# A change to a kernel

A Trainium2 kernel in Tile. Each change is traced through the code before it is run; then its result is given, and at the end why.

## The inputs

From the reference program:

~~~python
D_MODEL = 1024
BATCH = 1
SEQ = 256
DEPTH = 1
GRID_W = 64
CTX_LEN = 256
HEAD_DIM = 64
ATT_HEADS = 8
ATT_KV_HEADS = 2
ATT_GROUPS = ATT_HEADS // ATT_KV_HEADS
ATT_DIM = ATT_HEADS * HEAD_DIM
KV_DIM = ATT_KV_HEADS * HEAD_DIM
WINDOW = 128
BLOCK = 128
ROPE_BASE = 10000.0
ATT_SCALE = HEAD_DIM ** -0.5
NEG_INF = -1e30
RWKV_HEADS = 8
RWKV_DIM = RWKV_HEADS * HEAD_DIM
DECAY_LORA = 64
ICL_LORA = 64
GATE_LORA = 128
GN_EPS = 64e-5
N_EXPERTS = 32
TOP_K = 4
D_EXPERT = D_MODEL
SWIGLU_LIMIT = 7.0
SWIGLU_ALPHA = 1.702
MOE_BLOCK = 128
RMS_EPS = 1e-6
ATT_COLS = ATT_DIM + 2 * KV_DIM
RWKV_SIZES = (RWKV_DIM, RWKV_DIM, RWKV_DIM, DECAY_LORA, DECAY_LORA, ICL_LORA, ICL_LORA, GATE_LORA)
RWKV_COLS = sum(RWKV_SIZES)
RWKV_OFFSETS = tuple(int(o) for o in np.cumsum(RWKV_SIZES)[:-1])
GATE_COLS = 2 * D_MODEL
PROJ_COLS = ATT_COLS + RWKV_COLS + GATE_COLS
F32 = jnp.float32
kernel_name = 'hybrid_gqa_rwkv7_moe_diffusion_layer'
~~~

The reference program's inputs, by name, type and shape:

~~~text
x: float32 [1, 256, 1024]
c: float32 [1, 1024]
ctx: float32 [1, 256, 1024]
c_ctx: float32 [1024]
w_ada: float32 [1, 1024, 6144]
b_ada: float32 [1, 6144]
g_pre_mix: float32 [1, 1024]
g_post_mix: float32 [1, 1024]
g_pre_ffn: float32 [1, 1024]
g_post_ffn: float32 [1, 1024]
w_in: float32 [1, 1024, 4736]
b_in: float32 [1, 4736]
mu_prev: float32 [1, 1920]
mu_next: float32 [1, 1920]
att_sinks: float32 [1, 8]
w0_f: float32 [1, 512]
w0_b: float32 [1, 512]
w2_f: float32 [1, 64, 512]
w2_b: float32 [1, 64, 512]
a0_f: float32 [1, 512]
a0_b: float32 [1, 512]
a2_f: float32 [1, 64, 512]
a2_b: float32 [1, 64, 512]
g2: float32 [1, 128, 512]
k_k: float32 [1, 512]
k_a: float32 [1, 512]
r_k: float32 [1, 8, 64]
ln_x_w: float32 [1, 512]
ln_x_b: float32 [1, 512]
w_up_att: float32 [1, 512, 1024]
w_up_rwkv: float32 [1, 512, 1024]
w_out: float32 [1, 1024, 1024]
w_router: float32 [1, 1024, 32]
b_router: float32 [1, 32]
w_gate_up: float32 [1, 32, 1024, 2048]
b_gate_up: float32 [1, 32, 2048]
w_down: float32 [1, 32, 1024, 1024]
b_down: float32 [1, 32, 1024]
~~~

## The kernel

This version passes the check below. Parts that the changes do not touch are left out, as marked.

~~~python
import math
from contextlib import ExitStack
import concourse.bass as bass
import concourse.tile as tile
from concourse import mybir
from concourse._compat import with_exitstack
F32 = mybir.dt.float32
I32 = mybir.dt.int32
AF = mybir.ActivationFunctionType
ALU = mybir.AluOpType
PSUM = bass.MemoryType.PSUM
AX = mybir.AxisListType
D = 1024
T = 256
NE = 32
# ... lines 16 to 22 left out
SLOT = 64
SPILL = True
K0, WL, AL, R0, V0, GL, KA, VA, Q0, G0 = 0, 4, 5, 6, 10, 14, 15, 16, 17, 22
NT_IN = 38
_PC = {}
def _layout():
    o = 0
    for name, n in (("c", 16), ("bada", 16), ("gpre", 8), ("rb", 15), ("mup", 15), ("mun", 15),
                    ("qb", 4), ("kb", 1), ("w0", 8), ("a0", 8), ("kk", 4), ("ka", 4), ("rk", 4),
                    ("lnw", 4), ("lnb", 4), ("gb", 16)):
# ... lines 33 to 35 left out
NPC = _layout()
CO = {}
def _clayout():
    o = 0
    for name, n in (("bones", 128), ("cen", 128), ("rot", 128), ("cos", 256), ("sin", 256),
                    ("am0", 128), ("am1", 128), ("sm0", 128), ("sm1", 128), ("scan", 512)):
# ... lines 42 to 48 stand in the diff
NCO = _clayout()
@with_exitstack
def kernel_body(ctx: ExitStack, tc: tile.TileContext, A, out, dbg=None, stop=None):
    nc = tc.nc
    PE, V, S, G = nc.tensor, nc.vector, nc.scalar, nc.gpsimd
    dma = nc.sync.dma_start
    def mm(o, lhsT, rhs, start=True, stop=True):
        PE.matmul(o, lhsT, rhs, start=start, stop=stop)
    def show(name, ap):
        if dbg is not None and name in dbg:
            dma(dbg[name], ap)
    psum = ctx.enter_context(tc.tile_pool(name="psum", bufs=1, space=PSUM))
    heap = ctx.enter_context(tc.tile_pool(name="heap", bufs=1))
    work = ctx.enter_context(tc.tile_pool(name="work", bufs=1))
    keep = ctx.enter_context(tc.tile_pool(name="keep", bufs=1))
    dram = ctx.enter_context(tc.tile_pool(name="dram", bufs=1, space=bass.MemoryType.DRAM))
    banks = {"pm": 4, "pf": 2, "pa": 2}
    works = {"wz": 4, "we": 5}
    def view(t, shape, p0=0):
        n = 1
        for d in shape[1:]:
            n *= d
        v = t[p0:p0 + shape[0], 0:n]
        if len(shape) == 3:
            v = v.rearrange("p (a b) -> p a b", b=shape[2])
        elif len(shape) == 4:
            v = v.rearrange("p (a b c) -> p a b c", b=shape[2], c=shape[3])
        return v
    def bank(tag, shape=(128, 512)):
        return view(psum.tile([128, 512], F32, tag=tag, name=tag, bufs=banks[tag]), shape)
    def U(slot, name, shape=(128, 2048)):
        return view(heap.tile([128, 2048], F32, tag="u" + slot, name=name), shape)
    def W(tag, name, shape):
        return view(work.tile([128, 520], F32, tag=tag, name=name, bufs=works[tag]), shape)
    def small(name, n, bufs=2):
        return work.tile([128, n], F32, tag=name, name=name, bufs=bufs)
    cst2 = keep.tile([128, NCO - 2048], F32, name="cst2")
    pc = keep.tile([128, NPC], F32, name="pc")
    dma(pc, A["pcol"])
    dma(cst2, A["cst"][:, 2048:])
    xin = []
    for i in range(2):
        t = U(("a3", "a4")[i], "xin", (128, 2, D))
# ... lines 92 to 101 stand in the diff
        t = cst
        if o >= 2048:
            t, o = cst2, o - 2048
        return t[:, o + a:o + (n if b is None else b)]
    def P(name, i=0, n=None):
        o, m = _PC[name]
        return pc[:, o + i:o + i + (1 if n is None else n)]
    ident = C("ident")
    silu = keep.tile([128, 8, 2], F32, name="silu")
    cT = keep.tile([128, 8, 32], F32, name="cT")
    G.memset(cT, 0.0)
    cv = P("c", 0, 16).rearrange("p (k r) -> p k r", r=2)
    S.activation(silu, cv, AF.Tanh, scale=0.5)
    V.tensor_scalar(silu, silu, 1.0, 0.5, op0=ALU.add, op1=ALU.mult)
# ... lines 116 to 119 left out
        S.activation(junk, src, AF.Square, accum_out=ss)
# ... lines 121 to 124 left out
    hTs = [U(f"h{i}", f"hT{i}", (128, 4, 512)) for i in range(2)]
    def hT(k):
        return hTs[k // 4][:, k % 4, :]
    for i in range(4):
        rs = rms_scale(xin[i], "a5")
        V.tensor_scalar(xin[i], xin[i], rs, None, op0=ALU.mult)
    for k in range(8):
        tp = bank("pm", (128, 4, 128))
        for i in range(4):
            PE.transpose(tp[:, i, :], xin[i][:, k * 128:(k + 1) * 128], ident)
        if k % 2:
# ... lines 136 to 187 stand in the diff
    V.tensor_tensor(c0, P("mup", 0, 15), P("mun", 0, 15), op=ALU.add)
    V.tensor_scalar(c0, c0, -1.0, 1.0, op0=ALU.mult, op1=ALU.add)
    V.tensor_tensor(bc0, P("rb", 0, 15), c0, op=ALU.mult)
    V.tensor_scalar(hw0, P("w0", 0, 8), 0.5, None, op0=ALU.mult)
    V.tensor_scalar(ha0, P("a0", 0, 8), 0.5, None, op0=ALU.mult)
    V.tensor_scalar(hka, P("ka", 0, 4), 0.5, None, op0=ALU.mult)
    V.tensor_scalar(oka, P("ka", 0, 4), -0.5, 1.0, op0=ALU.mult, op1=ALU.add)
    V.tensor_scalar(nkkc, P("kk", 0, 4), -1.0, None, op0=ALU.mult)
    V.tensor_scalar(qb8, P("qb", 0, 4), ATT_SCALE, None, op0=ALU.mult)
    hgb = keep.tile([128, 16], F32, name="hgb")
    V.tensor_scalar(hgb, P("gb", 0, 16), 0.5, None, op0=ALU.mult)
    sinks = keep.tile([128, 8], F32, name="sinks")
    dma(sinks, A["sinks"].partition_broadcast(128))
    bvr = keep.tile([128, 128], F32, name="bvr")
    dma(bvr, A["bv"].partition_broadcast(128))
# ... lines 203 to 209 stand in the diff
        u = W("wz", "zu", (128, 512))
        psv = ps.rearrange("p (s t) -> p s t", t=256)
        uv = u[:, 0:n].rearrange("p (s t) -> p s t", t=256)
        S.activation(zp[:, 0:ns, 1:257], psv, AF.Identity, bias=P("rb", ti))
        S.activation(uv, psv, AF.Identity, bias=bc0[:, ti:ti + 1], scale=c0[:, ti:ti + 1])
        V.scalar_tensor_tensor(uv, zp[:, 0:ns, 0:256], P("mup", ti), uv, op0=ALU.mult, op1=ALU.add)
        V.scalar_tensor_tensor(dst.rearrange("p (s t) -> p s t", t=256), zp[:, 0:ns, 2:258], P("mun", ti), uv,
                               op0=ALU.mult, op1=ALU.add)
    kf, nkk = U("a3", "kf", (128, 4, 512)), U("a4", "nkk", (128, 4, 512))
    misc = U("a2", "thal", (128, 4, 512))
    th, al, gl = misc[:, 0], misc[:, 1], misc[:, 2, 0:256]
    rks = U("a5", "rks", (128, 2, 4, 256))
    rf, ksum = rks[:, 0], rks[:, 1]
    vf = U("a6", "vf", (128, 4, 512))
    for j in range(4):
        shifted(K0 + j, 512, kf[:, j])
    for j in range(4):
        sq = W("wz", "sq", (128, 512))
        S.activation(sq, kf[:, j], AF.Square, scale=P("kk", j))
        ps = bank("pm")
        mm(ps, C("bones"), sq)
        S.activation(nkk[:, j], ps, AF.Sqrt)
    shifted(WL, 512, th)
    shifted(AL, 512, al)
    S.activation(th, th, AF.Tanh)
    for j in range(4):
# ... lines 236 to 241 stand in the diff
    bkt0 = [U(f"b{d}", f"bkt0{d}", (128, 8, 4, 64)) for d in range(2)]
    dr_ch = dram.tile([2, 4, 128, 4, 448], F32, name="drch")
    dr_m = [dram.tile([2, 64, 8, 4, 64], F32, name=f"dm{s}") for s in range(2)]
    nfeat = [0]
    def chunks(t):
        return t.rearrange("p (c t) -> p c t", t=64)
    def feat(j, d):
        dp = slice(d * 64, d * 64 + 64)
# ... lines 250 to 256 left out
        ps = bank("pm")
        mm(ps, lora[dp, 0, j * 128:(j + 1) * 128], th[dp])
        tm = U("t0", "tm", (128, 4, 512))
        ld, cb, ti, kfac = (tm[:, q] for q in range(4))
        S.activation(ld, ps, AF.Tanh, scale=0.5, bias=hw0[:, d * 4 + j:d * 4 + j + 1])
# ... lines 262 to 270 left out
        S.activation(Ei, chunks(cb), AF.Exp, scale=-1.0)
# ... lines 272 to 277 left out
        ps = bank("pm")
        mm(ps, lora[dp, 1, j * 128:(j + 1) * 128], al[dp])
        S.activation(ti, ps, AF.Tanh, scale=0.5, bias=ha0[:, d * 4 + j:d * 4 + j + 1])
        S.activation(kfac, ti, AF.Identity, scale=hka[:, j:j + 1], bias=oka[:, j:j + 1])
# ... lines 282 to 296 left out
        for par in range(2):
            pr = slice(par * 64, par * 64 + 64)
# ... lines 299 to 318 left out
        for par in range(2):
            dma(dr_m[1][d, :, 2 * j + par], xt[0:64, :, par * 128:par * 128 + 64])
        for par in range(2):
            pr = slice(par * 64, par * 64 + 64)
# ... lines 323 to 332 left out
        ps = bank("pm", (128, 256))
# ... lines 334 to 336 left out
    qT = view(qkv[:, 0:1024], (128, 4, 256))
    kT = qkv[:, 1024:1536]
    vt = view(qkv[:, 1536:2048], (128, 4, 128))
    def rope(raw, dst):
        ps = bank("pf", (128, 256))
# ... lines 342 to 345 left out
        V.tensor_tensor(dst, dst, t, op=ALU.add)
    def att_keys():
        ps = proj(KA, 512)
        kraw = W("wz", "kraw", (128, 512))
        S.activation(kraw, ps, AF.Identity, bias=P("kb"))
        rope(kraw[:, 0:256], kT[:, 0:256])
        G.tensor_copy(kT[:, 256:512], kraw[:, 256:512])
    def att_values():
        w = load_in(VA)
        ps = bank("pf", (128, 4, 128))
        for i in range(4):
            for k in range(8):
                mm(ps[:, i, :], hT(k)[:, i * 128:(i + 1) * 128], w[:, k, :], k == 0, k == 7)
        V.tensor_tensor(vt, ps, bvr.unsqueeze(1).to_broadcast([128, 4, 128]), op=ALU.add)
    def att_queries(j):
        ps = proj(Q0 + j, 256)
        qraw = W("wz", "qraw", (128, 256))
        S.activation(qraw, ps, AF.Identity, bias=qb8[:, j:j + 1], scale=ATT_SCALE)
        rope(qraw, qT[:, j, :])
    def gate_low():
        shifted(GL, 256, gl)
        S.activation(gl, gl, AF.Tanh, scale=0.5)
        V.tensor_scalar(gl, gl, 0.5, 0.5, op0=ALU.mult, op1=ALU.add)
# ... lines 369 to 371 left out
    shifted(R0 + 1, 256, rf[:, 1])
    feat(0, 1)
    shifted(V0 + 1, 512, vf[:, 1])
    feat(1, 0)
    shifted(R0 + 2, 256, rf[:, 2])
    feat(1, 1)
    shifted(V0 + 2, 512, vf[:, 2])
    feat(2, 0)
    shifted(R0 + 3, 256, rf[:, 3])
    feat(2, 1)
    shifted(V0 + 3, 512, vf[:, 3])
# ... lines 383 to 388 stand in the diff
        mm(ps, lora[:, 2, j * 128:(j + 1) * 128], gl)
        S.activation(ggate[:, j, :], ps, AF.Copy)
    for par in range(2):
        G.tensor_copy(LCl[:, :, par:8:2, :].rearrange("p d j c -> p j d c"), LCP[par * 64:par * 64 + 64])
    def token_values(s, slot):
        cb0 = 4 - 4 * s
        xu = U(slot, f"xu{s}", (128, 8, 4, 64))
        for c2 in range(2):
            ps = bank("pm", (128, 4, 128))
            for j in range(4):
                PE.transpose(ps[:, j, :], vf[:, j, (cb0 + 2 * c2) * 64:(cb0 + 2 * c2 + 2) * 64], ident)
# ... lines 400 to 403 left out
    def inverse(s, slots):
        t1 = U(slots[0], "Mu").rearrange("l (m s t) -> l m s t", m=2, t=32)
# ... lines 406 to 428 left out
    def join(s, dx, slots):
# ... lines 430 to 434 left out
        for d in range(2):
# ... lines 436 to 438 left out
            l0, r0 = d * 64 + d * 32, d * 32
# ... lines 440 to 458 left out
    rows = [slice(0, 64), slice(64, 128)]
    yb = U("a4", "yb", (128, 2, 4, T))
    yT, attT = yb[:, 0], yb[:, 1]
    seen = set()
    def chain_step(s, i, fac, xu, Tt, nxt, first, last):
        cb0 = 4 - 4 * s
        cs = (i, 3 - i)
        x0 = [xu[0:64, :, c, :] for c in cs]
# ... lines 467 to 475 left out
        ex = [None, None]
# ... lines 477 to 497 left out
        def write():
            tile_n, cols_n = nxt
            for d in range(2):
                dst = tile_n[0:64, :, cols_n[d], :]
# ... lines 502 to 509 left out
        if s == 1:
            yp = bank("pm", (128, 2, 4, 64))
            for d in range(2):
                for h in range(8):
                    j, par = divmod(h, 2)
                    pr = rows[par]
                    _, _, rside, r = fac(d, h)
# ... lines 517 to 538 left out
    def fac1(ct):
        def f(d, h):
            j, par = divmod(h, 2)
# ... lines 542 to 553 left out
    for j in range(4):
        ps = bank("pm", (128, 256))
        mm(ps, C("cen"), yT[:, j])
        cen = W("we", "cen", (128, 256))
        S.activation(cen, ps, AF.Copy)
        sq = W("we", "gsq", (128, 256))
        V.tensor_tensor(sq, cen, cen, op=ALU.mult)
        ps2 = bank("pm", (128, 256))
        mm(ps2, C("bones"), sq)
        V.tensor_scalar(sq, ps2, 1.0 / 64, GN_EPS, op0=ALU.mult, op1=ALU.add)
        S.activation(sq, sq, AF.Sqrt)
        V.reciprocal(sq, sq)
        V.scalar_tensor_tensor(cen, cen, P("lnw", j), sq, op0=ALU.mult, op1=ALU.mult)
# ... lines 567 to 617 stand in the diff
        sg = U(("a6", "a1")[b], f"sg{b}", (128, 8, 256))
        for i in range(8):
            ps = proj(G0 + 8 * b + i, 256)
            S.activation(sg[:, i], ps, AF.Tanh, bias=hgb[:, 8 * b + i:8 * b + i + 1], scale=0.5)
            G.tensor_scalar(sg[:, i], sg[:, i], 0.5, 0.5, op0=ALU.mult, op1=ALU.add)
        gates.append(sg)
    wu = [U(("w0", "w1", "h0", "h1")[i], f"wu{i}", (128, 2, 1024)) for i in range(4)]
    for i in range(4):
        dma(wu[i], A["wup"][:, 2 * i:2 * i + 2])
    mg_t = U("a2", "merged", (128, 8, 256))
    for b in range(2):
        src = (attT, yT)[b]
        for t in range(8):
            ps = bank("pf", (128, 256))
            for k in range(4):
                mm(ps, wu[2 * b + k // 2][:, k % 2, t * 128:(t + 1) * 128], src[:, k], k == 0, k == 3)
            if b == 0:
                V.tensor_tensor(mg_t[:, t], ps, gates[0][:, t], op=ALU.mult)
            else:
# ... lines 637 to 674 stand in the diff
    x2t = U("q0", "x2", (128, 2, D))
    dma(x2t, A["xc"][0:T].rearrange("(i p) d -> p i d", p=128))
    hft = U("a3", "hf", (128, 2, D))
    x2 = [x2t[:, i] for i in range(2)]
    hf = [hft[:, i] for i in range(2)]
    for i in range(2):
        mx = [bank("pm") for _ in range(2)]
        ss = small("ssm", 2)
        for h in range(2):
            for k in range(8):
                mm(mx[h], mg_t[:, k, i * 128:(i + 1) * 128], wo[k // 2][:, k % 2, h * 512:(h + 1) * 512], k == 0, k == 7)
            S.activation(W("wz", "mj", (128, 512)), mx[h], AF.Square, accum_out=ss[:, h:h + 1])
# ... lines 687 to 689 left out
        V.reciprocal(ss[:, 0:1], ss[:, 0:1])
        for h in range(2):
            hs = slice(h * 512, h * 512 + 512)
            t = W("wz", "mx", (128, 512))
            V.scalar_tensor_tensor(t, mx[h], ss[:, 0:1], Gm[:, hs], op0=ALU.mult, op1=ALU.mult)
            V.tensor_tensor(x2[i][:, hs], x2[i][:, hs], t, op=ALU.add)
        rs = rms_scale(x2[i], "a5")
        V.scalar_tensor_tensor(hf[i], x2[i], rs, Af, op0=ALU.mult, op1=ALU.mult)
        V.tensor_tensor(hf[i], hf[i], Sf, op=ALU.add)
# ... lines 699 to 712 stand in the diff
            for k in range(4):
                PE.transpose(ps[:, k, :], hf[i][:, (4 * q + k) * 128:(4 * q + k + 1) * 128], ident)
            S.activation(hfT[i][:, 4 * q:4 * q + 4], ps, AF.Copy)
# ... lines 716 to 739 stand in the diff
            mm(ps, ones, mask[:, 0], True, False)
        mm(ps, C("tri"), mask[:, i], i == 0, True)
        V.scalar_tensor_tensor(posm[:, i], ps, 1.0, mask[:, i], op0=ALU.add, op1=ALU.mult)
        V.tensor_scalar(posm[:, i], posm[:, i], -1.0, None, op0=ALU.add)
# ... lines 744 to 754 stand in the diff
    dma(bgu, A["bgu"])
# ... lines 756 to 770 stand in the diff
        for i in range(2):
            o3, g3 = (t[:, i].rearrange("p (n s) -> p n s", s=SLOT) for t in (oh, og))
            pm = posm[:, i, e:e + n]
            if base:
                pb = small("pb", 4)
                V.tensor_scalar(pb[:, 0:n], pm, -float(base), None, op0=ALU.add)
                pm = pb[:, 0:n]
            V.tensor_tensor(o3, iota.unsqueeze(1).to_broadcast([128, n, SLOT]),
                            pm.unsqueeze(2).to_broadcast([128, n, SLOT]), op=ALU.is_equal)
            G.tensor_tensor(g3, o3, gate[:, i, e:e + n].unsqueeze(2).to_broadcast([128, n, SLOT]), op=ALU.mult)
        return oh, og
    def gather(oh, n, dst):
        w = n * SLOT
        per = 512 // w
        for k0 in range(0, 8, per):
            ps = bank("pa", (128, per, w))
            for k in range(per):
# ... lines 788 to 794 stand in the diff
                for h in range(2):
                    c = m * 1024 + h * 512
                    mm(gu[m][h * 64:h * 64 + 64], xT[:, k], wg[k][:, c:c + 512], k == 0, k == 7)
        gus = [W("wz", f"gus{m}", (128, 512)) for m in range(2)]
        S.activation(gus[0], gu[0], AF.Copy)
        V.tensor_copy(gus[1], gu[1])
        fT = []
        for m in range(2):
            ps = bank("pf", (128, 4, 128))
            for b in range(4):
                PE.transpose(ps[:, b, :], gus[m][:, b * 128:(b + 1) * 128], ident)
            t = W("wz", f"f{m}", (128, 8, 64))
            V.tensor_tensor(t, ps.rearrange("p b (h s) -> p (b h) s", h=2),
                            bgu[:, m, e].unsqueeze(2).to_broadcast([128, 8, 64]), op=ALU.add)
            fT.append(t)
        g, u = fT
        V.tensor_scalar(g, g, LIMIT, None, op0=ALU.min)
        V.tensor_scalar(u, u, LIMIT, -LIMIT, op0=ALU.min, op1=ALU.max)
        sg = W("wz", "sgm", (128, 8, 64))
        S.activation(sg, g, AF.Tanh, scale=0.5 * ALPHA)
# ... lines 815 to 820 stand in the diff
                k = hh * 4 + b
                for n in range(2):
                    ro = (n ^ par) * 64
                    mm(dn[ro:ro + 64], hT[:, b, hh], wd[k // 2][:, k % 2, n * 512:(n + 1) * 512],
                       b == 0 and hh == 0, b == 3 and hh == 1)
        pr = slice(par * 64, par * 64 + 64)
        for n in range(2):
            ro = (n ^ par) * 64
            S.activation(yt[n][pr], dn[ro:ro + 64], AF.Copy, scale=0.5)
    def combine(og, cols, rows, yt, W):
        ps = bank("pf", (128, 2, 128))
        for i in range(2):
            PE.transpose(ps[0:rows, i], og[:, i, cols], ident)
        gt = W("wz", "gt", (128, 2, 128))
        S.activation(gt[0:rows], ps[0:rows], AF.Copy)
        for i in range(2):
            for n in range(2):
# ... lines 838 to 863 stand in the diff
        if r == 0:
# ... lines 865 to 896 stand in the diff
        V.tensor_tensor(y[:, i], y[:, i], x2t[:, i], op=ALU.add)
        dma(out[i * 128:(i + 1) * 128, :], y[:, i])
def pack(inputs):
    import numpy as np
    f = np.float32
    g = {k: np.asarray(v) for k, v in inputs.items()}
    def cols(v):
        return np.asarray(v).reshape(-1, 128).T
# ... lines 905 to 922 left out
    parts = {
        "c": np.stack([cols(g["c"][0]), cols(g["c_ctx"])], -1).reshape(128, 16),
        "bada": cols(g["b_ada"][0][:2048]),
        "gpre": cols(g["g_pre_mix"][0]),
        "rb": bt[:, 0:15], "mup": cols(g["mu_prev"][0][rwt]), "mun": cols(g["mu_next"][0][rwt]),
        "qb": bt[:, Q0:Q0 + 4], "kb": bt[:, KA:KA + 1],
        "w0": np.concatenate([cols(g["w0_f"][0]), cols(g["w0_b"][0])], 1),
        "a0": np.concatenate([cols(g["a0_f"][0]), cols(g["a0_b"][0])], 1),
        "kk": cols(g["k_k"][0]), "ka": cols(g["k_a"][0]), "rk": cols(g["r_k"][0].reshape(-1)),
        "lnw": cols(g["ln_x_w"][0]), "lnb": cols(g["ln_x_b"][0]),
        "gb": bt[:, G0:G0 + 16],
    }
    pcol = np.zeros((128, NPC), f)
# ... lines 936 to 942 stand in the diff
    def put(name, v):
        a, n = CO[name]
        cst[:, a:a + n] = v
    i = np.arange(128)
    put("ident", np.eye(128))
    blk = (i[:, None] // 64 == i[None, :] // 64)
    put("bones", blk)
    put("cen", np.eye(128) - blk / 64.0)
    rot = np.zeros((128, 128), f)
# ... lines 952 to 962 left out
    put("cos", np.cos(ang.astype(f)))
    put("sin", np.sin(ang.astype(f)))
    put("am0", np.where(i[None, :] <= i[:, None], 0.0, -1e30))
    put("am1", np.where(i[None, :] >= i[:, None], 0.0, -1e30))
    s64, t64 = (i % 64)[:, None], (i % 64)[None, :]
    incl = (i >= 64)[None, :]
    put("sm0", np.where(incl, s64 <= t64, s64 < t64))
# ... lines 970 to 978 stand in the diff
    wur = g["w_up_rwkv"][0].reshape(4, 128, 1024)
    o["wup"] = np.concatenate([wua, wur], 0).transpose(1, 0, 2)
    o["wout"] = g["w_out"][0].reshape(8, 128, 1024).transpose(1, 0, 2)
    o["wr"] = g["w_router"][0].reshape(8, 128, 32).transpose(1, 0, 2)
    o["br"] = g["b_router"][0].reshape(1, 32)
    wgu = g["w_gate_up"][0].reshape(32, 8, 128, 1024, 2)
    o["wgu"] = np.ascontiguousarray(wgu.transpose(0, 1, 2, 4, 3)).reshape(32, 8, 128, 2048)
    o["wdn"] = np.ascontiguousarray(g["w_down"][0].reshape(32, 4, 2, 128, 1024).transpose(0, 1, 3, 2, 4))
    bgu = g["b_gate_up"][0].reshape(32, 2, 4, 128, 2)
    o["bgu"] = bgu.transpose(3, 4, 0, 2, 1).reshape(128, 2, 32, 8)
    o["bdn"] = g["b_down"][0]
# ... lines 990 to 1003 left out
~~~

## The check

Each version is built for the chip and then run in the instruction-level simulator with its race detector on. The run must end, and the outputs must be finite and agree with the reference within bounds. A version can fail by a data race, a semaphore race, a deadlock, NaN or inf, wrong values, a read of memory that it has not written, or a refusal by the build. The simulator fills memory that was never written with NaN and refuses most reads of bytes that still belong to an earlier tile. Tile gives a tile its slot at its first write; tiles of one tag take their slots in the order in which the code first writes them, while other ready work may be reordered; a deadlock over slots is found when the kernel is built.

## Change 1, to the kernel above

~~~diff
--- before.py
+++ after.py
@@ -42,7 +42,7 @@
         CO[name] = (o, n)
         o += n
     o = 2048
-    for name, n in (("ident", 128), ("tri", 128)):
+    for name, n in (("ident", 128), ("tri", 128), ("one", 2)):
         CO[name] = (o, n)
         o += n
     return o
@@ -92,10 +92,11 @@
         dma(t, A["xc"][i * 256:(i + 1) * 256].rearrange("(i p) d -> p i d", p=128))
         xin += [t[:, 0, :], t[:, 1, :]]
     wa = []
-    for k in range(8):
-        w = U(("s0", "s1", "b0", "b1", "x0", "x1", "j0", "j1")[k], "wa")
-        dma(w, A["wada"][k * 128:(k + 1) * 128, 0:2048])
+    for i in range(8):
+        w = U(("x0", "x1", "j0", "j1", "s0", "s1", "b0", "b1")[i], "wa")
         wa.append(w)
+        if i < 4:
+            dma(w, A["wada1"][0, i])
     cst = U("c", "cst")
     def C(name, a=0, b=None):
         o, n = CO[name]
@@ -136,52 +137,66 @@
             S.activation(hT(k), tp.rearrange("p a b -> p (a b)"), AF.Copy)
         else:
             V.tensor_copy(hT(k), tp.rearrange("p a b -> p (a b)"))
-    mrow = bank("pf")
-    for k in range(8):
-        for j in range(4):
-            mm(mrow[32 * j:32 * j + 32], cT[:, k, :], wa[k][:, j * 512:(j + 1) * 512], k == 0, k == 7)
-    mrs = W("wz", "mrs", (128, 512))
-    V.tensor_copy(mrs, mrow)
-    mtp = bank("pf", (128, 4, 128))
-    for b in range(4):
-        PE.transpose(mtp[:, b, :], mrs[:, b * 128:(b + 1) * 128], ident)
-    mod = keep.tile([128, 4, 4, 2], F32, name="mod")
-    V.tensor_tensor(mod, mtp.rearrange("p b (j r) -> p j b r", r=32)[:, :, :, 0:2],
-                    P("bada", 0, 16).rearrange("p (j b) -> p j b", b=4).unsqueeze(3).to_broadcast([128, 4, 4, 2]),
-                    op=ALU.add)
-    gb = P("gpre", 0, 8).rearrange("p (j b) -> p j b", b=4).unsqueeze(3).to_broadcast([128, 2, 4, 2])
-    V.scalar_tensor_tensor(mod[:, 2:4], mod[:, 2:4], 1.0, gb, op0=ALU.add, op1=ALU.mult)
-    for k in range(8):
-        for r in range(2):
-            dst = hT(k)[:, r * 256:(r + 1) * 256]
-            sc = mod[:, 2 + k // 4, k % 4, r:r + 1]
-            sh = mod[:, k // 4, k % 4, r:r + 1]
-            if r == 0:
-                S.activation(dst, dst, AF.Identity, bias=sh, scale=sc)
-            else:
-                V.tensor_scalar(dst, dst, sc, sh, op0=ALU.mult, op1=ALU.add)
+    mod = keep.tile([128, 2, 2, 4, 2], F32, name="mod")
+    def modulation(hf):
+        mrow = bank("pa")
+        for kk in range(4):
+            for kp in range(2):
+                for j in range(2):
+                    r0 = 64 * kp + 32 * j
+                    mm(mrow[r0:r0 + 32], cT[:, 2 * kk + kp, :],
+                       wa[4 * hf + kk][:, kp * 1024 + j * 512:kp * 1024 + j * 512 + 512], kk == 0, kk == 3)
+        mrs = W("wz", "mrs", (128, 512))
+        V.tensor_copy(mrs, mrow)
+        mtp = bank("pa", (128, 4, 128))
+        for b in range(4):
+            PE.transpose(mtp[:, b, :], mrs[:, b * 128:(b + 1) * 128], ident)
+        m5 = mtp.rearrange("p b (q j r) -> p q j b r", q=2, r=32)[:, :, :, :, 0:2]
+        ba = P("bada", 0, 16).rearrange("p (j h b) -> p j h b", h=2, b=4)[:, :, hf]
+        md = mod[:, :, hf]
+        V.tensor_tensor(md, m5[:, 0], ba.unsqueeze(3).to_broadcast([128, 2, 4, 2]), op=ALU.add)
+        V.tensor_tensor(md, m5[:, 1], md, op=ALU.add)
+        gb = P("gpre", 4 * hf, 4).unsqueeze(2).to_broadcast([128, 4, 2])
+        V.scalar_tensor_tensor(mod[:, 1, hf], mod[:, 1, hf], 1.0, gb, op0=ALU.add, op1=ALU.mult)
+        for b in range(4):
+            for r in range(2):
+                dst = hT(4 * hf + b)[:, r * 256:(r + 1) * 256]
+                sc, sh = mod[:, 1, hf, b, r:r + 1], mod[:, 0, hf, b, r:r + 1]
+                if r == 0:
+                    S.activation(dst, dst, AF.Identity, bias=sh, scale=sc)
+                else:
+                    V.tensor_scalar(dst, dst, sc, sh, op0=ALU.mult, op1=ALU.add)
+    pairs = {}
+    def load_in(ti):
+        p = ti // 2
+        if p not in pairs:
+            slots = ("w0", "w1", "t0") if p < 3 else ("w0", "w1")
+            pairs[p] = U(slots[p if p < 3 else (p - 3) % 2], "win", (128, 2, 1024))
+            dma(pairs[p], A["win"][p].rearrange("p a k c -> p a (k c)"))
+        return pairs[p][:, ti % 2].rearrange("p (k c) -> p k c", c=128)
+    def proj(ti, n, tag="pf", ps=None, ks=range(8)):
+        w = load_in(ti)
+        if ps is None:
+            ps = bank(tag, (128, n))
+        for k in ks:
+            mm(ps, w[:, k, :], hT(k)[:, 0:n], k == 0, k == 7)
+        return ps
+    for ti in range(0, 6, 2):
+        load_in(ti)
+    for i in range(4, 8):
+        dma(wa[i], A["wada1"][1, i - 4])
+    dma(cst, A["cst"][:, 0:2048])
+    lora = U("a1", "lora", (128, 3, 512))
+    dma(lora, A["lora"])
+    modulation(0)
+    first = [proj(ti, 512, "pf" if ti < 2 else "pm", ks=range(4)) for ti in range(6)]
+    modulation(1)
     for i in range(2):
         show(f"hT{i}", hTs[i])
     if stop == "hT":
         return
-    pairs = {}
-    def load_in(ti):
-        p = ti // 2
-        if p not in pairs:
-            pairs[p] = U(f"w{len(pairs) % 2}", "win", (128, 2, 1024))
-            dma(pairs[p], A["win"][p].rearrange("p a k c -> p a (k c)"))
-        return pairs[p][:, ti % 2].rearrange("p (k c) -> p k c", c=128)
-    def proj(ti, n):
-        w = load_in(ti)
-        ps = bank("pf", (128, n))
-        for k in range(8):
-            mm(ps, w[:, k, :], hT(k)[:, 0:n], k == 0, k == 7)
-        return ps
-    load_in(K0)
-    dma(cst, A["cst"][:, 0:2048])
-    lora = U("a1", "lora", (128, 3, 512))
-    load_in(K0 + 2)
-    dma(lora, A["lora"])
+    for ti in range(6):
+        proj(ti, 512, ps=first[ti], ks=range(4, 8))
     dpc = keep.tile([128, 64], F32, name="dpc")
     c0, bc0, hw0, ha0, hka, oka = (dpc[:, a:b] for a, b in ((0, 15), (15, 30), (30, 38), (38, 46), (46, 50), (50, 54)))
     nkkc, qb8 = dpc[:, 54:58], dpc[:, 58:62]
@@ -203,7 +218,7 @@
     ones = keep.tile([128, 128], F32, name="ones")
     G.memset(ones, 1.0)
     def shifted(ti, n, dst):
-        ps = proj(ti, n)
+        ps = first[ti] if ti < 6 else proj(ti, n)
         ns = n // 256
         zp = W("wz", "zp", (128, 2, 258))
         G.memset(zp[:, 0:ns, 0:258:257], 0.0)
@@ -236,6 +251,27 @@
         V.tensor_scalar(nkk[:, j], nkk[:, j], 1e-12, None, op0=ALU.max)
         V.reciprocal(nkk[:, j], nkk[:, j])
         V.scalar_tensor_tensor(nkk[:, j], kf[:, j], nkkc[:, j:j + 1], nkk[:, j], op0=ALU.mult, op1=ALU.mult)
+    dr_mod = dram.tile([4, 1024], F32, name="drmod")
+    nb = 0
+    for b in range(2):
+        acc = U(("s0", "q0")[b], "acc")
+        for k in range(8):
+            w = U(("b0", "b1", "x0", "x1", "j0", "j1")[nb % 6], "wb")
+            nb += 1
+            dma(w, A["wada2"][b, k])
+            if k == 0:
+                V.tensor_scalar(acc, w, cT[:, k, 0:1], None, op0=ALU.mult)
+            else:
+                V.scalar_tensor_tensor(acc, w, cT[:, k, 0:1], acc, op0=ALU.mult, op1=ALU.add)
+        mbg = [W("we", "mbg", (128, 512)) for _ in range(2)]
+        for i in range(2):
+            dma(mbg[i], A["mrow"][b, i])
+        ps = bank("pa")
+        for j in range(4):
+            mm(ps[32 * j:32 * j + 32], ones[:, 0:32], acc[:, j * 512:(j + 1) * 512])
+        V.tensor_tensor(mbg[0], ps, mbg[0], op=ALU.add)
+        V.scalar_tensor_tensor(mbg[0], mbg[0], C("one", b, b + 1), mbg[1], op0=ALU.add, op1=ALU.mult)
+        dma(dr_mod[2 * b:2 * b + 2].rearrange("a (h n) -> (a h) n", n=512), mbg[0][0:128:32])
     LCP = keep.tile([128, 4, 2, 8], F32, name="LCP")
     LCl = keep.tile([64, 2, 8, 8], F32, name="LCl")
     sc0 = [U(f"s{d}", f"sc0{d}", (128, 8, 4, 64)) for d in range(2)]
@@ -383,6 +419,10 @@
     feat(3, 0)
     gate_low()
     feat(3, 1)
+    att_keys()
+    att_values()
+    for j in range(4):
+        att_queries(j)
     bonv, ggate = ksum, rf
     for j in range(4):
         ps = bank("pm", (128, 256))
@@ -567,51 +607,40 @@
         V.scalar_tensor_tensor(cen, cen, P("lnb", j), bonv[:, j], op0=ALU.add, op1=ALU.add)
         V.tensor_tensor(yT[:, j], cen, ggate[:, j], op=ALU.mult)
     show("rwkT", yT)
-    att_keys()
-    att_values()
-    for j in range(4):
-        att_queries(j)
     unit = 0
     for qt in range(2):
-        ao = W("wz", "ao", (128, 4, 2, 64))
-        for g in range(2):
-            pr = rows[g]
-            mc = slice(128, 256) if qt == 0 else slice(0, 128)
-            for jp in range(2):
-                pb = U(("a1", "a2")[unit % 2], "prob")
-                unit += 1
-                pt = view(pb[:, 0:1024], (128, 2, 512))
-                pT = view(pb[:, 1024:2048], (128, 2, 4, 128))
-                st4 = small("st4", 8, 2)
-                nmx, rsum, es = st4[:, 0:2], st4[:, 2:4], st4[:, 4:6]
-                sk = sinks[:, g * 4 + jp * 2:g * 4 + jp * 2 + 2]
-                for jj in range(2):
-                    ps = bank("pa")
-                    mm(ps, qT[pr, jp * 2 + jj, qt * 128:qt * 128 + 128], kT[pr])
-                    V.tensor_tensor(ps[:, mc], ps[:, mc], C(f"am{qt}"), op=ALU.add)
-                    V.tensor_reduce(nmx[:, jj:jj + 1], ps, AX.X, ALU.max)
-                    V.tensor_scalar(nmx[:, jj:jj + 1], nmx[:, jj:jj + 1], sk[:, jj:jj + 1], -1.0,
-                                    op0=ALU.max, op1=ALU.mult)
-                    S.activation(pt[:, jj], ps, AF.Exp, bias=nmx[:, jj:jj + 1], accum_out=rsum[:, jj:jj + 1])
-                V.tensor_tensor(es, sk, nmx, op=ALU.add)
-                S.activation(es, es, AF.Exp)
-                V.tensor_tensor(rsum, rsum, es, op=ALU.add)
-                V.reciprocal(rsum, rsum)
-                for jj in range(2):
-                    ps = bank("pa", (128, 4, 128))
-                    for kc in range(4):
-                        PE.transpose(ps[:, kc, :], pt[:, jj, kc * 128:(kc + 1) * 128], ident)
-                    S.activation(pT[:, jj], ps, AF.Copy)
-                ps = bank("pa", (128, 2, 64))
-                for jj in range(2):
-                    for kc in range(4):
-                        mm(ps[:, jj], pT[:, jj, kc], vt[:, kc, pr], kc == 0, kc == 3)
-                for jj in range(2):
-                    V.tensor_scalar(ao[:, jp * 2 + jj, g], ps[:, jj], rsum[:, jj:jj + 1], None, op0=ALU.mult)
-        ps = bank("pa", (128, 4, 128))
+        mc = slice(128, 256) if qt == 0 else slice(0, 128)
+        qs = slice(qt * 128, qt * 128 + 128)
         for j in range(4):
-            PE.transpose(ps[:, j, :], ao[:, j].rearrange("p g v -> p (g v)"), ident)
-        V.tensor_copy(attT[:, :, qt * 128:qt * 128 + 128], ps)
+            pb = U(("a1", "a2")[unit % 2], "prob")
+            unit += 1
+            pt = view(pb[:, 0:1024], (128, 2, 512))
+            pT = view(pb[:, 1024:2048], (128, 2, 4, 128))
+            st4 = small("st4", 8, 2)
+            nmx, rsum, es = st4[:, 0:2], st4[:, 2:4], st4[:, 4:6]
+            sk = sinks[:, j:8:4]
+            for g in range(2):
+                ps = bank("pa")
+                mm(ps, qT[rows[g], j, qs], kT[rows[g]])
+                V.tensor_tensor(ps[:, mc], ps[:, mc], C(f"am{qt}"), op=ALU.add)
+                V.tensor_reduce(nmx[:, g:g + 1], ps, AX.X, ALU.max)
+                V.tensor_scalar(nmx[:, g:g + 1], nmx[:, g:g + 1], sk[:, g:g + 1], -1.0, op0=ALU.max, op1=ALU.mult)
+                S.activation(pt[:, g], ps, AF.Exp, bias=nmx[:, g:g + 1], accum_out=rsum[:, g:g + 1])
+            V.tensor_tensor(es, sk, nmx, op=ALU.add)
+            S.activation(es, es, AF.Exp)
+            V.tensor_tensor(rsum, rsum, es, op=ALU.add)
+            V.reciprocal(rsum, rsum)
+            for g in range(2):
+                G.tensor_scalar(pt[:, g], pt[:, g], rsum[:, g:g + 1], None, op0=ALU.mult)
+                ps = bank("pa", (128, 4, 128))
+                for kc in range(4):
+                    PE.transpose(ps[:, kc, :], pt[:, g, kc * 128:(kc + 1) * 128], ident)
+                S.activation(pT[:, g], ps, AF.Copy)
+            ps = bank("pa", (128, 128))
+            for kc in range(4):
+                for g in range(2):
+                    mm(ps[rows[g]], vt[:, kc, rows[g]], pT[:, g, kc], kc == 0, kc == 3)
+            S.activation(attT[:, j, qs], ps, AF.Copy)
     show("attT", attT)
     gates = []
     for b in range(2):
@@ -637,38 +666,11 @@
                 tt = W("wz", "mt", (128, 256))
                 V.tensor_tensor(tt, ps, gates[1][:, t], op=ALU.mult)
                 G.tensor_tensor(mg_t[:, t], mg_t[:, t], tt, op=ALU.add)
-    dr_g = dram.tile([1, 1024], F32, name="drg")
+    mods = [U(f"s{i}", f"mods{i}", (128, 2, 1024)) for i in range(2)]
+    for i in range(3):
+        dma(mods[i // 2][:, i % 2], dr_mod[i:i + 1].partition_broadcast(128))
+    Gm, Sf, Af = mods[0][:, 0], mods[0][:, 1], mods[1][:, 0]
     dr_x2 = dram.tile([T, D], F32, name="drx2")
-    acc = [U(f"s{b}", f"acc{b}") for b in range(2)]
-    nb = 0
-    for b in range(2):
-        G.memset(acc[b], 0.0)
-        dma(acc[b][0:1], A["bada2"][b:b + 1])
-        for k in range(8):
-            w = U(("q0", "t0")[nb % 2], "wb")
-            nb += 1
-            dma(w, A["wada"][k * 128:(k + 1) * 128, 2048 * (b + 1):2048 * (b + 2)])
-            V.scalar_tensor_tensor(acc[b], w, cT[:, k, 0:1], acc[b], op0=ALU.mult, op1=ALU.add)
-    grow = U("q0", "grow", (128, 2, 1024))
-    for i in range(2):
-        dma(grow[:, i], A["grow"][i:i + 1].partition_broadcast(128))
-    gfr = work.tile([1, 1024], F32, tag="gfr", name="gfr", bufs=1)
-    dma(gfr, A["grow"][2:3])
-    Gm, Sf, Af = acc[0][:, 0:1024], acc[0][:, 1024:2048], acc[1][:, 0:1024]
-    for n in range(8):
-        a = acc[n // 4][:, (n % 4) * 512:(n % 4 + 1) * 512]
-        hs = slice((n % 2) * 512, (n % 2 + 1) * 512)
-        ps = bank("pa")
-        mm(ps, ones, a)
-        if n < 2:
-            V.tensor_tensor(a, ps, grow[:, 0, hs], op=ALU.mult)
-        elif n < 4:
-            S.activation(a, ps, AF.Copy)
-        elif n < 6:
-            V.scalar_tensor_tensor(a, ps, 1.0, grow[:, 1, hs], op0=ALU.add, op1=ALU.mult)
-        else:
-            V.tensor_tensor(gfr[:, hs], ps[0:1], gfr[:, hs], op=ALU.mult)
-    dma(dr_g, gfr)
     wo = [U(("j0", "w0", "w1", "x0")[i], f"wo{i}", (128, 2, 1024)) for i in range(4)]
     for i in range(4):
         dma(wo[i], A["wout"][:, 2 * i:2 * i + 2])
@@ -699,14 +701,28 @@
     for i in range(2):
         dma(dr_x2[i * 128:(i + 1) * 128], x2[i])
     show("hf", hft)
+    wring = ["j1", "x1", "b0", "b1", "c", "a6", "h0", "h1", "a1", "a4", "j0", "w0", "w1", "x0", "a2", "q0", "t0"]
+    nw = [0]
+    wtiles = {}
+    def load_weights(e, t0, t1):
+        if e >= NE:
+            return
+        for t in range(t0, t1):
+            slot = wring[nw[0] % len(wring)]
+            nw[0] += 1
+            w = U(slot, "wx", (128, 2, 1024) if t >= 8 else (128, 2048))
+            dma(w, A["wgu"][e, t] if t < 8 else A["wdn"][e, t - 8])
+            wtiles[e, t] = w
+    load_weights(0, 0, 12)
     wr = W("we", "wr", (128, 8, NE))
     dma(wr, A["wr"])
     brr = small("brr", NE, 1)
     dma(brr, A["br"].partition_broadcast(128))
-    hfTt = U("t0", "hfT", (128, 2, 8, 128)) if False else U("t0", "hfT")
+    hfTt = U("t0", "hfT")
     hfT = [view(hfTt[:, i * 1024:(i + 1) * 1024], (128, 8, 128)) for i in range(2)]
     rt = keep.tile([128, 2, 4, NE], F32, name="rt")
     posm, mask, gate = rt[:, :, 0], rt[:, :, 1], rt[:, :, 2]
+    lg = small("lg", 2 * NE, 1).rearrange("p (i e) -> p i e", i=2)
     for i in range(2):
         for q in range(2):
             ps = bank("pm", (128, 4, 128))
@@ -716,24 +732,16 @@
         ps = bank("pm", (128, NE))
         for k in range(8):
             mm(ps, hfT[i][:, k], wr[:, k], k == 0, k == 7)
-        lg = small("lg", NE)
-        V.tensor_tensor(lg, ps, brr, op=ALU.add)
+        V.tensor_tensor(lg[:, i], ps, brr, op=ALU.add)
         m8 = small("m8", 8)
-        V.max(m8, lg)
+        V.max(m8, lg[:, i])
         m4 = small("m4", 8)
         V.memset(m4, -3.0e38)
         V.tensor_copy(m4[:, 0:4], m8[:, 0:4])
         rep = small("rep", NE)
-        V.match_replace(rep, m4, lg, -3.0e38)
-        V.tensor_tensor(mask[:, i], rep, lg, op=ALU.not_equal)
-        nm = small("nm", 2)
-        V.tensor_scalar(nm[:, 0:1], m8[:, 0:1], -1.0, None, op0=ALU.mult)
-        ex = small("exr", NE)
-        S.activation(ex, lg, AF.Exp, bias=nm[:, 0:1])
-        V.tensor_tensor(ex, ex, mask[:, i], op=ALU.mult)
-        V.tensor_reduce(nm[:, 1:2], ex, AX.X, ALU.add)
-        V.reciprocal(nm[:, 1:2], nm[:, 1:2])
-        V.tensor_scalar(gate[:, i], ex, nm[:, 1:2], None, op0=ALU.mult)
+        V.match_replace(rep, m4, lg[:, i], -3.0e38)
+        V.tensor_tensor(mask[:, i], rep, lg[:, i], op=ALU.not_equal)
+        V.tensor_scalar(lg[:, i], lg[:, i], m8[:, 0:1], None, op0=ALU.subtract)
     for i in range(2):
         ps = bank("pm", (128, NE))
         if i == 1:
@@ -744,11 +752,18 @@
     ps = bank("pm", (32, NE))
     for i in range(2):
         mm(ps[0:1], ones[:, 0:1], mask[:, i], i == 0, i == 1)
+    gs = small("gs", 2, 1)
+    S.activation(lg, lg, AF.Exp)
+    V.tensor_tensor(lg, lg, mask, op=ALU.mult)
+    V.tensor_reduce(gs, lg, AX.X, ALU.add)
+    V.reciprocal(gs, gs)
+    V.tensor_tensor(gate, lg, gs.unsqueeze(2).to_broadcast([128, 2, NE]), op=ALU.mult)
     cnt = keep.tile([1, NE], I32, name="cnt")
     V.tensor_copy(cnt, ps[0:1])
     show("rt", rt[:, :, 0:3])
     if stop == "router":
         return
+    load_weights(1, 0, 5)
     iota = keep.tile([128, SLOT], F32, name="iota")
     G.iota(iota, pattern=[[1, SLOT]], base=0, channel_multiplier=0, allow_small_or_imprecise_dtypes=True)
     bgu = W("we", "bgu", (128, 2, NE, 8))
@@ -756,15 +771,16 @@
     bdn = U("s0", "bdn", (32, D))
     dma(bdn, A["bdn"])
     y = U("a5", "y", (128, 2, D))
-    for i in range(2):
-        ps = bank("pf", (32, 128))
-        PE.transpose(ps, gate[:, i], ident)
-        gT = W("wz", "gT", (32, 128))
-        V.tensor_copy(gT, ps)
-        for h in range(2):
-            ps = bank("pa")
-            mm(ps, gT, bdn[:, h * 512:(h + 1) * 512])
-            V.tensor_copy(y[:, i, h * 512:(h + 1) * 512], ps)
+    def start_y():
+        for i in range(2):
+            ps = bank("pf", (32, 128))
+            PE.transpose(ps, gate[:, i], ident)
+            gT = W("wz", "gT", (32, 128))
+            V.tensor_copy(gT, ps)
+            for h in range(2):
+                ps = bank("pa")
+                mm(ps, gT, bdn[:, h * 512:(h + 1) * 512])
+                V.tensor_copy(y[:, i, h * 512:(h + 1) * 512], ps)
     def one_hot(e, n, base):
         tg = (lambda a: W("we", a, (128, 2, n * SLOT))) if n > 1 else (lambda a: view(small(a, 128, 1), (128, 2, 64)))
         oh, og = tg(f"oh{n}"), tg(f"og{n}")
@@ -788,7 +804,7 @@
                 for i in range(2):
                     mm(ps[:, k, :], hf[i][:, (k0 + k) * 128:(k0 + k + 1) * 128], oh[:, i], i == 0, i == 1)
             S.activation(dst[:, k0:k0 + per], ps, AF.Copy)
-    def ffn(e, wg, wd, xT, yt, par, W):
+    def ffn_up(e, wg, xT, W):
         gu = [bank("pm"), bank("pm")]
         for k in range(8):
             for m in range(2):
@@ -815,6 +831,8 @@
         V.scalar_tensor_tensor(sg, sg, 1.0, g, op0=ALU.add, op1=ALU.mult)
         hT = W("wz", "hT", (128, 4, 2, 64))
         V.scalar_tensor_tensor(hT.rearrange("p b h s -> p (b h) s"), u, 1.0, sg, op0=ALU.add, op1=ALU.mult)
+        return hT
+    def ffn_down(wd, hT, yt, par):
         dn = bank("pa")
         for b in range(4):
             for hh in range(2):
@@ -838,26 +856,33 @@
                 ps = bank("pa")
                 mm(ps, gt[0:rows, i], yt[n][0:rows])
                 V.tensor_tensor(y[:, i, n * 512:(n + 1) * 512], ps, y[:, i, n * 512:(n + 1) * 512], op=ALU.add)
-    scr = U("s0", "scr", (128, 4, 512))
-    scr4 = work.tile([128, 512], F32, tag="scr4", name="scr4", bufs=1)
-    place = {"gus0": 0, "sgm": 0, "y10": 0, "gus1": 1, "hT": 1, "f0": 2, "y11": 2, "f1": 3, "gt": 3, "x1": 4}
+    scr4 = [work.tile([128, 512], F32, tag=f"scr{i}", name=f"scr{i}", bufs=1) for i in range(2)]
+    place = {"gus0": 0, "sgm": 0, "y10": 0, "gus1": 1, "f0": 2, "y11": 2, "f1": 3, "gt": 3, "x1": 4, "hT": 5}
+    dr_h = dram.tile([2, 128, 512], F32, name="drh")
     def SW(tag, name, shape):
-        return view(scr[:, place[name]] if place[name] < 4 else scr4, shape)
-    wring = ["j1", "x1", "b0", "b1", "c", "a6", "h0", "h1", "a1", "a4", "j0", "w0", "w1", "x0", "a2", "q0", "t0"]
-    nw = [0]
-    wtiles = {}
-    def load_weights(e, t0, t1):
-        if e >= NE:
-            return
-        for t in range(t0, t1):
-            slot = wring[nw[0] % len(wring)]
-            nw[0] += 1
-            w = U(slot, "wx", (128, 2, 1024) if t >= 8 else (128, 2048))
-            dma(w, A["wgu"][e, t] if t < 8 else A["wdn"][e, t - 8])
-            wtiles[e, t] = w
+        return view(scr[:, place[name]] if place[name] < 4 else scr4[place[name] - 4], shape)
+    def spill_up(e, wg, b):
+        with tc.If(cvs[e] > b * SLOT):
+            if b < 3:
+                spill_up(e, wg, b + 1)
+            o1, _ = one_hot(e, 1, b * SLOT)
+            x1 = SW("", "x1", (128, 8, 64))
+            gather(o1, 1, x1)
+            hT = ffn_up(e, wg, x1, SW)
+            if b > 1:
+                dma(dr_h[b - 2], hT.rearrange("p b h s -> p (b h s)"))
+    def spill_down(e, wd, b):
+        with tc.If(cvs[e] > b * SLOT):
+            _, g1 = one_hot(e, 1, b * SLOT)
+            hT = SW("", "hT", (128, 4, 2, 64))
+            if b > 1:
+                dma(hT.rearrange("p b h s -> p (b h s)"), dr_h[b - 2])
+            y1 = [SW("", f"y1{n}", (128, 512)) for n in range(2)]
+            ffn_down(wd, hT, y1, 0)
+            combine(g1, slice(0, 64), 64, y1, SW)
+            if b < 3:
+                spill_down(e, wd, b + 1)
     cvs = nc.values_load_multi_w_load_instructions(cnt[0:1, 0:NE], min_val=0, max_val=T)[1]
-    ahead = len(wring) - 12
-    load_weights(0, 0, 12)
     xT = None
     for e in range(NE):
         q, r = divmod(e, 4)
@@ -865,32 +890,29 @@
             oh, og = one_hot(e, 4, 0)
             xT = U("s1", "xT", (128, 8, 256))
             gather(oh, 4, xT)
-        load_weights(e + 1, 0, ahead)
         wg = [wtiles[e, t] for t in range(8)]
         wd = [wtiles[e, t] for t in range(8, 12)]
         par = e % 2
         if par == 0:
             yt = [W("we", "yt", (128, 512)) for _ in range(2)]
-        ffn(e, wg, wd, xT[:, :, r * 64:r * 64 + 64], yt, par, W)
+        hT = ffn_up(e, wg, xT[:, :, r * 64:r * 64 + 64], W)
+        if e == 0:
+            start_y()
+            scr = U("s0", "scr", (128, 4, 512))
+        if SPILL:
+            spill_up(e, wg, 1)
+        load_weights(e + 1, 5, 12)
+        load_weights(e + 2, 0, 1)
+        ffn_down(wd, hT, yt, par)
         if par == 1:
             combine(og, slice((r - 1) * 64, (r + 1) * 64), 128, yt, W)
         if SPILL:
-            def spill(b):
-                with tc.If(cvs[e] > b * SLOT):
-                    o1, g1 = one_hot(e, 1, b * SLOT)
-                    x1 = SW("", "x1", (128, 8, 64))
-                    gather(o1, 1, x1)
-                    y1 = [SW("", f"y1{n}", (128, 512)) for n in range(2)]
-                    ffn(e, wg, wd, x1, y1, 0, SW)
-                    combine(g1, slice(0, 64), 64, y1, SW)
-                    if b < 3:
-                        spill(b + 1)
-            spill(1)
-        load_weights(e + 1, ahead, 12)
+            spill_down(e, wd, 1)
+        load_weights(e + 2, 1, 5)
     x2t = U("b0", "x2b", (128, 2, D))
     dma(x2t, dr_x2.rearrange("(i p) d -> p i d", p=128))
     Gf = U("b1", "Gf", (128, D))
-    dma(Gf, dr_g.partition_broadcast(128))
+    dma(Gf, dr_mod[3:4].partition_broadcast(128))
     for i in range(2):
         rs = rms_scale(y[:, i], "a3")
         V.scalar_tensor_tensor(y[:, i], y[:, i], rs, Gf, op0=ALU.mult, op1=ALU.mult)
@@ -936,7 +958,9 @@
     for k, (a, n) in _PC.items():
         pcol[:, a:a + n] = parts[k]
     o["pcol"] = pcol
-    o["wada"] = g["w_ada"][0]
+    wa = g["w_ada"][0]
+    o["wada1"] = wa[:, :2048].reshape(4, 2, 128, 2, 2, 512).transpose(4, 0, 2, 1, 3, 5).reshape(2, 4, 128, 2048)
+    o["wada2"] = wa[:, 2048:].reshape(8, 128, 2, 2048).transpose(2, 0, 1, 3)
     o["lora"] = np.stack([np.concatenate([g["w2_f"][0], g["w2_b"][0]], 0),
                           np.concatenate([g["a2_f"][0], g["a2_b"][0]], 0), g["g2"][0]], 1)
     cst = np.zeros((128, NCO), f)
@@ -970,9 +994,17 @@
     put("sm1", np.where(incl, s64 >= t64, s64 > t64))
     put("tri", i[:, None] < i[None, :])
     put("scan", np.broadcast_to((np.arange(512) % 64 != 0), (128, 512)))
+    one = np.zeros((128, 2), f)
+    one[[0, 32], 1] = 1.0
+    put("one", one)
     o["cst"] = cst
-    o["bada2"] = g["b_ada"][0][2048:].reshape(2, 2048)
-    o["grow"] = np.stack([g["g_post_mix"][0], g["g_pre_ffn"][0], g["g_post_ffn"][0]])
+    mr = np.zeros((2, 2, 128, 512), f)
+    bb = g["b_ada"][0][2048:].reshape(2, 4, 512)
+    gg = np.stack([g["g_post_mix"][0], np.ones(1024, f), g["g_pre_ffn"][0], g["g_post_ffn"][0]]).reshape(2, 4, 512)
+    for j in range(4):
+        mr[:, 0, 32 * j] = bb[:, j]
+        mr[:, 1, 32 * j] = gg[:, j]
+    o["mrow"] = mr
     o["sinks"] = g["att_sinks"][0][[0, 1, 2, 3, 4, 5, 6, 7]].reshape(1, 8)
     o["bv"] = b_in[640:768].reshape(1, 128)
     wua = g["w_up_att"][0][qperm].reshape(4, 128, 1024)
~~~

### Trace

1. The diff, hunk by hunk.
   - `_clayout` and `put("one", ...)` add two columns to `cst2`.
   - `wa` takes its slots in a new order, with DMAs from `wada1`.
   - `modulation(hf)` works on `pa` banks. `load_in` picks the slot from `p`. `proj` takes `tag`, `ps` and `ks`. `first` holds six banks.
   - `shifted` takes `first[ti]` for ti < 6.
   - The `wada2` block uses `acc` in s0/q0, `mbg` in `we`, one `pa` bank and `dr_mod`.
   - The attention projections move before `bonv`, and the attention loop is redone per head pair.
   - `mods` is read from `dr_mod`. The expert weight ring moves up. The router softmax is batched.
   - `ffn` splits into `ffn_up` and `ffn_down`, and spill splits with `dr_h` and a second `scr` tile.
   - `pack` gains `wada1`, `wada2` and `mrow`.

2. Constants. After `o = 2048`: ident at 2048, tri at 2176, one at 2304, NCO 2306. `cst2` has 258 columns, and `C("one", b, b + 1)` reads column 256 + b. For b = 1, rows 0 and 32 hold 1.0, which are j = 0, 1, the scale row of `Af`. For b = 0 the column is zero. The `gg` order is post_mix, ones, pre_ffn, post_ffn, matching Gm, Sf, Af, Gf.

3. `modulation`. Rows are `r0 = 64 * kp + 32 * j`, one quadrant per (kp, j), and each quadrant group starts at kk = 0 and stops at kk = 3. Is interleaving the four groups in one bank harmful? The Trainium skill's PSUM page says trn2 `first_mm` clears only the quadrants written, so each group keeps its sum. The two kp halves are added by `m5[:, 0]` and `m5[:, 1]`, each instruction having one PSUM tensor input. The `wada1` reshape gives (hf, kk, p, kp, j, 512), as the index `kp * 1024 + j * 512` reads it. Closed.

4. The banks of `first`. Tiles 0 and 1 take both `pf` banks, tiles 2..5 all four `pm` banks. `modulation(1)` uses only `pa`. Does the `bones` loop stall? It takes four `pm` banks before `shifted(WL)` and `shifted(AL)` free `first[4]` and `first[5]`. The tiles of `first[2]` and `first[3]` are free after `shifted(2)` and `shifted(3)`. Even if j = 2 must wait for `first[4]`, the two pending `sq` tiles leave two `wz` slots for the `zp` and `zu` of WL, so that work can run. No cycle here.

5. Slots of `win`. Each heap tag `w0`, `w1`, `t0` has one slot (pool `bufs=1`). The old line was `U(f"w{len(pairs) % 2}", ...)`, alternating by order of first use. The new line is `slots[p if p < 3 else (p - 3) % 2]`. By hand:
   - p = 0, 1, 2 go to w0, w1, t0.
   - p = 3 to w0, p = 4 to w1, p = 5 to w0, p = 6 to w1, p = 7 to w0, p = 8 to w1.

6. Are the pairs used in order of p? R0 = 6 and V0 = 10. The printed order is `shifted(R0 + 1)` (ti 7, p 3), `feat(0, 1)`, `shifted(V0 + 1)` (ti 11, p 5), `shifted(R0 + 2)` (8, p 4), `shifted(V0 + 2)` (12, p 6), `shifted(R0 + 3)` (9, p 4), `shifted(V0 + 3)` (13, p 6). Lines 369 to 371 are left out, so the ti 6 and ti 10 calls are not seen. The printed tail alone shows p 4, p 6, p 4, p 6, and both map to w1.

7. Run the w1 case.
   - `shifted(R0 + 2)` creates `pairs[4]` in w1 and DMAs it.
   - `shifted(V0 + 2)` calls `load_in(12)`. p = 6 is not in `pairs`, so a new tile of tag w1 is made and its first write is the DMA. The one slot must be released by `pairs[4]`.
   - `shifted(R0 + 3)` calls `load_in(9)`. p = 4 is in `pairs`, so no reload occurs, and its matmuls read the old `pairs[4]` tile. That tile is therefore released only after the matmuls of ti 9.

   Under the old rule first uses alternated, so p 4 and p 6 landed in different slots.

8. Can the scheduler run the ti 9 matmuls before the DMA of pair 6? Their output is `bank("pf", (128, n))`. The output of ti 12 is also a `pf` tile, written earlier in the code. Tiles of one tag are first written in code order, so the ti 9 bank cannot be first written before the ti 12 bank. The ti 12 bank is first written by a matmul reading `pairs[6]`, which waits for its DMA, which waits for the release of `pairs[4]`, which waits for ti 9. This is a closed cycle: the DMA of pair 6, ti 12 matmul, ti 9 matmul, release of pair 4, the DMA of pair 6. The two `pf` banks do not help, since the order and not the count blocks it.

9. The same shape holds for p 3 and p 5 on w0. Whichever order the unseen ti 6 and ti 10 calls have, if they stand before `shifted(R0 + 1)`, one pair is used again after the other was allocated. The w1 cycle stands without those lines.

10. Remaining places, briefly. The DMA source `mbg[0][0:128:32]` steps partitions in dim 0 only. `dr_mod` rows are written before `mods` reads them. In the attention loop, `ps[rows[g]]` puts the two groups in different quadrants, and `pt` is normalised by GpSimd in SBUF. In the spill code, `spill_up` leaves block 1 in `scr4[1]` last, blocks 2 and 3 go through `dr_h`, and `spill_down` reads block 1 first. `scr` is bound at e = 0 before `spill_up` uses it. None of these comes before the cycle.

11. Weighing. Arithmetic and packing agree where printed. The slot rule of `load_in` gives p 4 and p 6 one slot while their uses interleave, and the `pf` order keeps the later use behind the blocked one. This depends on no schedule and is met when the kernel is built. The forecast is a deadlock over slots.

Verdict before the run: it deadlocks (chance of passing: 4 in 100).

### Result

The version deadlocked.

~~~text
DeadlockException: Deadlock detected!
Tile win_513 (needed by I-514, InstDMACopy from kernel.py::175) is waiting for a slot of tag 'uw0' of pool 'heap' (bufs=1); all of that tag's slots are held by win_495.
Tile win_885 (needed by I-886, InstDMACopy from kernel.py::175) is waiting for a slot of tag 'uw1' of pool 'heap' (bufs=1); all of that tag's slots are held by win_789.
Tile wu2_3115 (needed by I-3119, InstDMACopy from kernel.py::655) is waiting for a slot of tag 'uh0' of pool 'heap' (bufs=1); all of that tag's slots are held by hT0_96.
Tile wu3_3116 (needed by I-3120, InstDMACopy from kernel.py::655) is waiting for a slot of tag 'uh1' of pool 'heap' (bufs=1); all of that tag's slots are held by hT1_97.
Tile wx_3343 (needed by I-3344, InstDMACopy from kernel.py::714) is waiting for a slot of tag 'uc' of pool 'heap' (bufs=1); all of that tag's slots are held by cst_89.
Tile mods0_3234 (needed by I-3236, InstDMACopy from kernel.py::671) is waiting for a slot of tag 'us0' of pool 'heap' (bufs=1); all of that tag's slots are held by sc00_487.
Tile mods1_3235 (needed by I-3238, InstDMACopy from kernel.py::671) is waiting for a slot of tag 'us1' of pool 'heap' (bufs=1); all of that tag's slots are held by sc01_488.
If the tiles on a line above must be live at the same time, raise bufs= for their tag or give some of them another tag.
  line 1032, in kernel: with tile.TileContext(nc) as tc:
~~~

## Trying a fix

Steps 5 to 9 found it. `win_885`, blocked on `uw1` by `win_789`, matches the pair 6 and pair 4 cycle; `win_513`, blocked on `uw0` by `win_495`, is likely pair 5 against pair 3. A repair can alternate slots by order of first load.

~~~diff
--- before.py
+++ after.py
@@ -171,6 +171,7 @@
         p = ti // 2
         if p not in pairs:
-            slots = ("w0", "w1", "t0") if p < 3 else ("w0", "w1")
-            pairs[p] = U(slots[p if p < 3 else (p - 3) % 2], "win", (128, 2, 1024))
+            n = len(pairs)
+            slot = ("w0", "w1", "t0")[n] if n < 3 else ("w0", "w1")[(n - 3) % 2]
+            pairs[p] = U(slot, "win", (128, 2, 1024))
             dma(pairs[p], A["win"][p].rearrange("p a k c -> p a (k c)"))
         return pairs[p][:, ti % 2].rearrange("p (k c) -> p k c", c=128)
~~~

Pairs 0, 1, 2 keep w0, w1, t0. Pairs 3, 5, 4, 6 then take w0, w1, w0, w1, so interleaved partners never share a slot, and pair 7 follows pair 4 after its last use. Space is unchanged. The remaining risk is a fault that the deadlock hid, most likely where the moved attention projections or the spill split meet left-out lines; the printed ring counts and slots show none. Chance of passing: 84 in 100.

The patched version passed the check.

The run confirms that choosing slots by order of first load cures the fault; the patched version was not run on a chip. It adds no ordering, gives up no part of the change and keeps the third slot `t0`. The forecast's order "Pairs 3, 5, 4, 6" guesses at the left-out lines 369 to 371, though pair 5 before pair 3 would also be safe. The printed lines show no other place to mend.

## Why change 1 failed

The rule that decides the case is Tile's: a tile takes its slot at its first write, tiles of one tag are first written in code order, and with `bufs=1` the next tile waits for the last use of the one before. Before the change, `len(pairs) % 2` alternated the slots by first load, so a pair that was read again never shared a tag with the pair loaded in between.

On a chip. The build stops while the instructions are being ordered, so no program exists and nothing reaches a chip.

The trace in hindsight. The forecast was right. Steps 7 and 8 decided it, with the `uw1` cycle through the order of the `pf` banks; the message shows the slot wait, and the `pf` order comes from the code. Step 9 named the `uw0` couple on the condition that the calls for ti 6 and ti 10 stand before `shifted(R0 + 1)`, and the message lists `uw0` too. Step 4's closing of the `bones` loop holds: the patched version keeps that order and passed. The closures of steps 2, 3 and 10 stand in the patched version as well, and it passed.

To carry over. When a cached loader's slot choice changes from order of first use to an index, list the calls in code order and look for a single-slot tag that gets a new tile before the last use of the one it holds. Such a place deadlocks when that last use must itself wait for the new tile or its users, as the order of the `pf` banks makes it wait here.
